# A change to a kernel

A Trainium2 kernel in Tile. Each change is traced through the code before it is run; then its result is given, and at the end why.

## The inputs

From the reference program:

~~~python
D_MODEL = 1024
BATCH = 1
SEQ = 1024
DEPTH = 1
N_MEM = 256
MIX_WIDTH = D_MODEL
POOL_WIDTH = MIX_WIDTH // 2
POOL_GROUPS = 4
POOL_GROUP_DIM = POOL_WIDTH // POOL_GROUPS
POOL_WINDOWS = (2, 4, 8, 16)
GLA_VALUE_WIDTH = MIX_WIDTH - POOL_WIDTH
GLA_KEY_WIDTH = GLA_VALUE_WIDTH // 2
GLA_HEADS = 4
GLA_DK = GLA_KEY_WIDTH // GLA_HEADS
GLA_DV = GLA_VALUE_WIDTH // GLA_HEADS
GLA_GATE_RANK = 16
GLA_GATE_NORMALIZER = 16.0
GLA_CHUNK = 64
OFF_Q = POOL_WIDTH
OFF_K = OFF_Q + GLA_KEY_WIDTH
OFF_V = OFF_K + GLA_KEY_WIDTH
OFF_G = OFF_V + GLA_VALUE_WIDTH
OFF_R = OFF_G + GLA_GATE_RANK
IN_PROJ_WIDTH = OFF_R + GLA_VALUE_WIDTH
XATTN_HEADS = 4
XATTN_HEAD_DIM = D_MODEL // XATTN_HEADS
D_FF = 2816
CONV_WIDTH = 3
EPS = 1e-6
kernel_name = 'hybrid_pool_gla_memxattn_convffn'
_drawn_inputs = setup_inputs
def setup_inputs(seed: int = 0) -> dict:
    key = jax.random.key(seed)
    ks = jax.random.split(key, 24)
    f32 = jnp.float32
    L = DEPTH
    def nrm(k, shape, scale):
        return jax.random.normal(k, shape, f32) * scale
    def gain(k, shape):
        return 1.0 + 0.05 * jax.random.normal(k, shape, f32)
    return {
        'x': jax.random.normal(ks[0], (BATCH, SEQ, D_MODEL), f32),
        'mem': jax.random.normal(ks[1], (BATCH, N_MEM, D_MODEL), f32),
        'norm_mix_w': gain(ks[2], (L, D_MODEL)),
        'w_in': nrm(ks[3], (L, D_MODEL, IN_PROJ_WIDTH), D_MODEL ** -0.5),
        'pool_w': nrm(ks[4], (L, POOL_GROUPS, POOL_GROUP_DIM, POOL_GROUP_DIM), POOL_GROUP_DIM ** -0.5),
        'pool_scale': 0.5 + 0.05 * jax.random.normal(ks[5], (L, POOL_WIDTH), f32),
        'gk_w2': nrm(ks[6], (L, GLA_GATE_RANK, GLA_KEY_WIDTH), GLA_GATE_RANK ** -0.5),
        'gk_b': nrm(ks[7], (L, GLA_KEY_WIDTH), 0.1),
        'gla_norm_w': gain(ks[8], (L, GLA_DV)),
        'w_out': nrm(ks[9], (L, MIX_WIDTH, D_MODEL), MIX_WIDTH ** -0.5),
        'norm_xattn_w': gain(ks[10], (L, D_MODEL)),
        'norm_mem_w': gain(ks[11], (L, D_MODEL)),
        'xattn_wq': nrm(ks[12], (L, D_MODEL, D_MODEL), D_MODEL ** -0.5),
        'xattn_wkv': nrm(ks[13], (L, D_MODEL, 2 * D_MODEL), D_MODEL ** -0.5),
        'xattn_wo': nrm(ks[14], (L, D_MODEL, D_MODEL), D_MODEL ** -0.5),
        'norm_ffn_w': gain(ks[15], (L, D_MODEL)),
        'ffn_w_up': nrm(ks[16], (L, D_MODEL, 2 * D_FF), D_MODEL ** -0.5),
        'ffn_conv_w': nrm(ks[17], (L, CONV_WIDTH, 2 * D_FF), CONV_WIDTH ** -0.5),
        'ffn_conv_b': nrm(ks[18], (L, 2 * D_FF), 0.01),
        'ffn_w_down': nrm(ks[19], (L, D_FF, D_MODEL), D_FF ** -0.5),
        'norm_final_w': gain(ks[20], (D_MODEL,)),
    }
def setup_inputs(seed=0):
    import zlib
    import numpy as np
    out = dict(_drawn_inputs(seed))
    spreads = {}
    factors = {'gk_b': 3.033,
     'norm_xattn_w': 8.0,
     'norm_mem_w': 7.453,
     'ffn_conv_b': 48.639,
     'norm_ffn_w': 8.0}
    for name, (base, spread) in spreads.items():
        noise = np.random.default_rng([zlib.crc32(name.encode()), seed]).standard_normal(out[name].shape)
        drawn = base * np.exp(spread * noise) if base else spread * noise
        out[name] = __import__('jax').numpy.asarray(drawn.astype(out[name].dtype))
    for name, factor in factors.items():
        out[name] = (out[name] * factor).astype(out[name].dtype)
    return out
~~~

## The kernel

This version passes the check below. Lines that stand in the diff are not repeated here, as marked.

~~~python
from contextlib import ExitStack
import concourse.bass as bass
import concourse.tile as tile
from concourse import mybir
from concourse.masks import make_identity
from concourse._compat import with_exitstack
F32 = mybir.dt.float32
F32R = mybir.dt.float32r
AF = mybir.ActivationFunctionType
ALU = mybir.AluOpType
AX = mybir.AxisListType
PSUM = bass.MemoryType.PSUM
P = 128
T = 1024
D = 1024
KT = D // P
TB = 512
NB = T // TB
M = 256
DFF = 2816
NF = DFF // P
EPS = 1e-6
WINDOWS = (2, 4, 8, 16)
HALO = 16
OFF_Q, OFF_K, OFF_V, OFF_R = 512, 768, 1024, 1552
class Pair:
    def __init__(self, hi, lo):
        self.hi, self.lo = hi, lo
    def __getitem__(self, idx):
        return Pair(self.hi[idx], self.lo[idx])
@with_exitstack
def hybrid_layer(ctx: ExitStack, tc: tile.TileContext, x, mem, norm_mix_w, w_in, pool_w, pool_scale,
                 gk_w2, gk_b, gla_norm_w, w_out, norm_xattn_w, norm_mem_w, wq, wkv, wo,
# ... lines 34 to 41 stand in the diff
    psA = psum.enter_context(tc.tile_pool(name="psA", bufs=5, space=PSUM))
    psB = psum.enter_context(tc.tile_pool(name="psB", bufs=3, space=PSUM))
    uid = [0]
    def nm(s):
        uid[0] += 1
        return f"{s}{uid[0]}"
    def f4(*shape):
        return big.tile([P, *shape], F32, tag="big", name=nm("f"))
    def r4(*shape):
        return big.tile([P, *shape], F32R, tag="big", name=nm("r"))
    def t2(n=528):
        return tmp.tile([P, n], F32, tag="tmp", name=nm("t"))
    def sc(n):
        return small.tile([P, n], F32, tag="small", name=nm("s"))
    def bankA():
        return psA.tile([P, 512], F32, tag="psA", name=nm("pa"))
    def bankB():
        return psB.tile([P, 512], F32, tag="psB", name=nm("pb"))
    def mm3(ps, l, r, start, stop):
        nc.tensor.matmul(ps, l.hi, r.hi, start=start, stop=False)
        nc.tensor.matmul(ps, l.hi, r.lo, start=False, stop=False)
        nc.tensor.matmul(ps, l.lo, r.hi, start=False, stop=stop)
    def split(dst, src, scale=None):
        if scale is None:
            nc.scalar.activation(dst.hi, src, AF.Copy)
            nc.vector.tensor_tensor(dst.lo, src, dst.hi.bitcast(F32), ALU.subtract)
        else:
            nc.scalar.activation(dst.hi, src, AF.Copy, scale=scale)
            nc.vector.scalar_tensor_tensor(dst.lo, src, scale, dst.hi.bitcast(F32), ALU.mult, ALU.subtract)
    def cols(src, c0):
        return src[:, c0:c0 + P].rearrange("(k p) c -> p k c", p=P), KT, P
    def rows(src, k0, nk, c0, n):
        return src[k0 * P:(k0 + nk) * P, c0:c0 + n].rearrange("(k p) c -> p k c", p=P), nk, n
# ... lines 75 to 97 stand in the diff
    plan = []
    def job(specs, gen):
        j = Job(specs, gen)
        ws.specs.extend(specs)
        plan.append(j)
        return j
    def step():
        if not plan or not plan[0].open:
            return None
        j = plan[0]
        if not hasattr(j.gen, "__next__"):
            j.gen = j.gen()
        for cost in j.gen:
            return cost
        j.done = True
        plan.pop(0)
        return 0.0
    def fill(us):
        while us > 0:
            c = step()
            if c is None:
                return
            us -= c
    def finish(j):
        while not j.done:
            plan[0].open = True
            step()
# ... lines 125 to 139 stand in the diff
    class Feat:
        def __init__(self, n, nk=KT):
            self.per = 1024 // n
            self.hi = [r4(self.per, n) for _ in range(nk // self.per)]
            self.lo = [r4(self.per, n) for _ in range(nk // self.per)]
        def k(self, k):
            return Pair(self.hi[k // self.per][:, k % self.per, :], self.lo[k // self.per][:, k % self.per, :])
        def put(self, k0, nk, c0, n, src, scale=None):
            for j in range(0, nk, self.per):
                m = min(self.per, nk)
# ... lines 150 to 176 stand in the diff
        for i in range(len(tiles)):
# ... lines 178 to 188 stand in the diff
    def vg_job(b):
        def gen():
            v = vv[b] = [f4(2, 512), f4(2, 512)]
            g = gl[b] = t2(64).rearrange("p (t c) -> p t c", t=4)
            for half in range(2):
                banks = [bankA() for _ in range(4)]
                yield from proj_tok([ps[:, 0:264] for ps in banks], hmix[b], KT, 4, 264)
                for i, ps in enumerate(banks):
                    vt = v[i // 2][:, i % 2, :]
                    if half == 0:
                        nc.scalar.activation(vt[:, 0:264], ps[:, 0:264], AF.Copy)
                    else:
                        nc.vector.tensor_copy(g[:, i, :], ps[:, 248:264])
                        nc.scalar.activation(vt[:, 264:512], ps[:, 0:248], AF.Copy)
        return job([rows(w_in, kc, 4, OFF_V + half * 264, 264) for half in range(2) for kc in (0, 4)], gen)
    def feat_job(src, c0, nf, h, evac, n=TB):
# ... lines 205 to 211 stand in the diff
        def evac(f, ps):
            if f == 0:
                dst[b] = f4(2, TB)
            nc.scalar.activation(dst[b][:, f, :], ps, AF.Copy)
        return feat_job(w_in, off, 2, lambda: hmix[b], evac)
    def r_job(b):
# ... lines 218 to 224 stand in the diff
        nc.tensor.matmul(ps, poolw[:, g, :], pooled[:, 0:TB], start=True, stop=True)
        split(mixs[b].k(g), ps, pscale(g))
    def pool_job(b):
        def gen():
# ... lines 229 to 235 stand in the diff
                if b + 1 < NB:
                    nc.vector.tensor_copy(phalo[:, g, :], pt[:, TB:])
                s, o = pt, 0
                for j in range(g + 1):
                    d = 1 << j
                    o += d
                    s2 = t2()
                    nc.vector.tensor_tensor(s2[:, o:], s[:, o:], s[:, o - d:TB + HALO - d], ALU.add)
                    s = s2
                pooled = s2 = t2()
                nc.vector.scalar_tensor_tensor(pooled[:, 0:TB], s[:, HALO:], 1.0 / w, pt[:, HALO:], ALU.mult,
                                               ALU.subtract)
                if b == 0:
                    nc.vector.tensor_tensor(pooled[:, 0:w], s[:, HALO:HALO + w], invcnt[:, 0:w], ALU.mult)
                    nc.vector.tensor_tensor(pooled[:, 0:w], pooled[:, 0:w], pt[:, HALO:HALO + w], ALU.subtract)
                if pend:
                    pool_mm(*pend)
                    yield 0.9
                pend = (b, g, pooled)
            yield from spare(5.0)
            pool_mm(*pend)
        return job([cols(w_in, g * P) for g in range(4)], gen)
    def spare(us):
# ... lines 259 to 276 stand in the diff
        if f == 0:
            att["K"] = Feat(M)
        att["K"].put(f, 1, 0, M, ps.unsqueeze(1))
    def vmem_gen():
        V = att["V"] = [Pair(r4(D), r4(D)) for _ in range(2)]
        for half in range(2):
            banks = [bankA() for _ in range(2)]
            yield from proj_tok(banks, att["m"], KT, 2, 512)
# ... lines 285 to 296 stand in the diff
    for b in range(NB):
        J["vg", b] = vg_job(b)
        J["k", b] = kq_job(b, OFF_K, kf)
# ... lines 300 to 324 stand in the diff
    nc.gpsimd.dma_start(out=rows_a[0:88, :], in_=conv_w[0:2, :].rearrange("w (f p) -> (w f) p", p=P))
    nc.gpsimd.dma_start(out=rows_b[0:44, :], in_=conv_w[2, :].rearrange("(f p) -> f p", p=P))
    nc.gpsimd.dma_start(out=rows_b[44:88, :], in_=conv_b.rearrange("(f p) -> f p", p=P))
    nc.gpsimd.dma_start(out=rows_b[88:92, :], in_=pool_scale.rearrange("(f p) -> f p", p=P))
    nc.gpsimd.dma_start(out=rows_b[92:93, :], in_=gla_norm_w.rearrange("(f p) -> f p", p=P))
    gkw = const.tile([17, 256], F32, name="gkw")
    nc.gpsimd.dma_start(out=gkw[0:16, :], in_=gk_w2)
    nc.gpsimd.dma_start(out=gkw[16:17, :], in_=gk_b.rearrange("(o c) -> o c", o=1))
    poolw = const.tile([P, 4, P], F32, name="poolw")
    nc.gpsimd.dma_start(out=poolw, in_=pool_w.rearrange("g c d -> c g d"))
    tm = const.tile([P, 130], F32, name="tm")
    nc.gpsimd.memset(tm, 0.0)
    nc.gpsimd.memset(tm[0:64, 0:64], -0.0625)
    nc.gpsimd.memset(tm[64:128, 64:128], 0.0625)
    nc.gpsimd.memset(tm[0:64, 128:129], 0.0625)
    nc.gpsimd.memset(tm[64:128, 129:130], 0.0625)
    nc.gpsimd.affine_select(out=tm[0:64, 0:64], in_=tm[0:64, 0:64], pattern=[[-1, 64]], compare_op=ALU.is_gt,
                            fill=0.0, base=0, channel_multiplier=1)
    nc.gpsimd.affine_select(out=tm[64:128, 64:128], in_=tm[64:128, 64:128], pattern=[[1, 64]],
                            compare_op=ALU.is_ge, fill=0.0, base=0, channel_multiplier=-1)
    invcnt = const.tile([P, 16], F32, name="invcnt")
    for t in range(16):
# ... lines 347 to 355 stand in the diff
    vec = const.tile([P, 181], F32, name="vec")
    def make_vec():
        ps = bankB()
        nc.tensor.transpose(ps[:, 0:88], rows_a[0:88, :], ident[0:88, 0:88])
        nc.tensor.transpose(ps[:, 88:181], rows_b[0:93, :], ident[0:93, 0:93])
        nc.vector.tensor_copy(vec, ps[:, 0:181])
    def cw(j, f):
        return vec[:, j * 44 + f:j * 44 + f + 1]
    def cb(f):
        return vec[:, 132 + f:133 + f]
    def pscale(g):
        return vec[:, 176 + g:177 + g]
    gnw = vec[:, 180:181]
    def gla(b):
        lg = f4(4, 256)
        ps = bankB()
        for i in range(4):
# ... lines 373 to 378 stand in the diff
                c = 2 * j + i
# ... lines 380 to 387 stand in the diff
        v, k, q = vv[b], kf[b], qf[b]
        pend = None
        for c in range(4):
            first = b == 0 and c == 0
            cs = slice(c * P, (c + 1) * P)
            vc = v[c // 2][:, c % 2, :]
            ps = bankB()
            gm = ps[:, 0:260].rearrange("p (h i) -> p h i", h=2)
            for hp in range(2):
                nc.tensor.matmul(gm[:, hp, :], lg[:, c, hp * P:(hp + 1) * P], tm, start=True, stop=True)
            e1 = t2(260).rearrange("p (h i) -> p h i", h=2)
            nc.scalar.activation(e1, gm, AF.Exp)
            kk = t2(512)
# ... lines 401 to 407 stand in the diff
                                               ALU.mult, ALU.mult)
            nc.vector.tensor_tensor(ks, ks, k[:, :, cs], ALU.mult)
            if not first:
                for hp in range(2):
                    nc.vector.tensor_scalar(state[:, hp, :], state[:, hp, :], e1[:, hp, P:P + 1], None, ALU.mult)
            if pend:
                pend()
            yield 3.0
            ps = bankB()
            for hp in range(2):
                nc.tensor.matmul(ps[:, hp * 256:(hp + 1) * 256], ks[:, hp, :],
                                 qs[:, hp, :, :].rearrange("p h i -> p (h i)"), start=True, stop=True)
            st = t2(512)
            nc.scalar.activation(st, ps, AF.Copy)
            st3 = st.rearrange("p (h i) -> p h i", h=4)
            nc.gpsimd.affine_select(out=st3, in_=st3, pattern=[[0, 4], [1, P]], compare_op=ALU.is_ge, fill=0.0,
                                    base=0, channel_multiplier=-1)
            ps = bankB()
            for hp in range(2):
                nc.tensor.transpose(ps[:, hp * P:(hp + 1) * P], ks[:, hp, :], ident)
            nc.scalar.activation(kt, ps[:, 0:256], AF.Copy)
            yield 2.5
            po = bankB()
            for h in range(4):
                hp, hh = h // 2, h % 2
                o = po[:, h * P:(h + 1) * P]
                nc.tensor.matmul(o, st3[:, h, :], vc[:, h * P:(h + 1) * P], start=True, stop=first)
                if not first:
                    nc.tensor.matmul(o, qs[:, hp, hh, :], state[:, hp, :], start=False, stop=True)
            if not (b == NB - 1 and c == 3):
                ps = bankB()
                kv = ps.rearrange("p (h e) -> p h e", h=2)
                for hp in range(2):
                    nc.tensor.matmul(kv[:, hp, :], kt[:, hp * P:(hp + 1) * P], vc[:, hp * 256:(hp + 1) * 256],
                                     start=True, stop=True)
                for hh in range(2):
                    ps_ = slice(64 * hh, 64 * hh + 64)
                    kvd = kv[ps_, :, hh * P:(hh + 1) * P]
                    if first:
                        nc.vector.tensor_copy(state[ps_, :, :], kvd)
                    else:
                        nc.vector.tensor_tensor(state[ps_, :, :], kvd, state[ps_, :, :], ALU.add)
                for hp in range(2):
                    nc.vector.tensor_scalar(state[:, hp, :], state[:, hp, :], e1[:, hp, P + 1:P + 2], None, ALU.mult)
            on = t2(512)
            on3 = on.rearrange("p (h e) -> p h e", h=4)
            po3 = po.rearrange("p (h e) -> p h e", h=4)
# ... lines 455 to 466 stand in the diff
                ps3 = ps.rearrange("p (h e) -> p h e", h=4)
                m = t2(512).rearrange("p (h e) -> p h e", h=4)
                for j in range(2):
                    nc.vector.scalar_tensor_tensor(m[:, 2 * j:2 * j + 2, :], ps3[:, 2 * j:2 * j + 2, :], gnw,
                                                   rr[b][j][:, :, cs], ALU.mult, ALU.mult)
                mixs[b].put(4, 4, c * P, P, m)
            pend = close
# ... lines 474 to 481 stand in the diff
    finish(J["q", 0])
# ... lines 483 to 489 stand in the diff
    mixs[1] = Feat(TB)
    allow(("r", 1), ("p", 1))
# ... lines 492 to 562 stand in the diff
    def wide():
        return psA.tile([P, T], F32, tag="psA2", name=nm("pw"))
    FP = 2
    gs = [None] * NF
    def conv(ps, f):
        c = f4(T)
        nc.scalar.activation(c, ps, AF.Identity, bias=cb(f), scale=cw(2, f))
        nc.vector.scalar_tensor_tensor(c[:, 1:], ps[:, 0:T - 1], cw(1, f), c[:, 1:], ALU.mult, ALU.add)
        nc.vector.scalar_tensor_tensor(c[:, 2:], ps[:, 0:T - 2], cw(0, f), c[:, 2:], ALU.mult, ALU.add)
# ... lines 572 to 605 stand in the diff
        return job([rows(w_down, part * FP, FP, half * 512, 512) for half in range(2)], gen)
    ups, downs = [], []
    for part in range(NF // FP):
# ... lines 609 to 626 stand in the diff
def kernel(**inputs):
    import numpy as _np
    import concourse.bacc as _bacc
    from concourse.bass_utils import run_bass_kernel_spmd as _run
    nc = _bacc.Bacc("TRN2", target_bir_lowering=False, num_devices=1)
    arrays, args = {}, []
    for name in _INS:
        a = _np.ascontiguousarray(inputs[name])
        if name != "norm_final_w":
            a = a.reshape(a.shape[1:])
        arrays[f"in_{name}_dram"] = a
        args.append(nc.dram_tensor(f"in_{name}_dram", a.shape, mybir.dt.from_np(a.dtype), kind="ExternalInput").ap())
    args.append(nc.dram_tensor("out_0_dram", (T, D), F32, kind="ExternalOutput").ap())
    with tile.TileContext(nc) as tc:
        hybrid_layer(tc, *args)
    r = _run(nc, [arrays], core_ids=[0])
    return r.results[0]["out_0_dram"].reshape(1, T, D)
~~~

## The check

Each version is built for the chip and then run in the instruction-level simulator with its race detector on. The run must end, and the outputs must be finite and agree with the reference within bounds. A version can fail by a data race, a semaphore race, a deadlock, NaN or inf, wrong values, a read of memory that it has not written, or a refusal by the build. The simulator fills memory that was never written with NaN and refuses most reads of bytes that still belong to an earlier tile. Tile gives a tile its slot at its first write; tiles of one tag take their slots in the order in which the code first writes them, while other ready work may be reordered; a deadlock over slots is found when the kernel is built.

## Change 1, to the kernel above

~~~diff
--- before.py
+++ after.py
@@ -34,8 +34,8 @@
                  norm_ffn_w, w_up, conv_w, conv_b, w_down, norm_final_w, out):
     nc = tc.nc
     const = ctx.enter_context(tc.tile_pool(name="const", bufs=1))
-    big = ctx.enter_context(tc.tile_pool(name="big", bufs=36))
-    wts = ctx.enter_context(tc.tile_pool(name="wts", bufs=3))
+    big = ctx.enter_context(tc.tile_pool(name="big", bufs=40))
+    wts = ctx.enter_context(tc.tile_pool(name="wts", bufs=4))
     tmp = ctx.enter_context(tc.tile_pool(name="tmp", bufs=6))
     small = ctx.enter_context(tc.tile_pool(name="small", bufs=8))
     psum = ExitStack()
@@ -75,23 +75,30 @@
     class Stream:
         AHEAD = 2
         def __init__(self):
-            self.specs, self.loaded, self.pos = [], [], 0
+            self.specs, self.units, self.pos, self.raw = [], [], 0, None
         def load(self, upto):
-            while len(self.loaded) < min(upto, len(self.specs)):
-                src, a, b = self.specs[len(self.loaded)]
-                raw = wts.tile([P, a, b], F32, tag="wraw", name=nm("wr"))
-                nc.sync.dma_start(out=raw, in_=src)
-                w = Pair(wts.tile([P, a, b], F32R, tag="whi", name=nm("wh")),
-                         wts.tile([P, a, b], F32R, tag="wlo", name=nm("wl")))
-                nc.scalar.activation(w.hi, raw, AF.Copy)
-                nc.vector.tensor_tensor(w.lo, raw, w.hi.bitcast(F32), ALU.subtract)
-                self.loaded.append(w)
+            while len(self.units) < min(upto, 2 * len(self.specs)):
+                src, a, b = self.specs[len(self.units) // 2]
+                half = len(self.units) % 2
+                if half == 0:
+                    self.raw = wts.tile([P, a, b], F32, tag="wraw", bufs=2, name=nm("wr"))
+                    dma(self.raw, src)
+                raw = self.raw[:, half * (a // 2):(half + 1) * (a // 2), :]
+                w = Pair(wts.tile([P, a // 2, b], F32R, tag="whi", name=nm("wh")),
+                         wts.tile([P, a // 2, b], F32R, tag="wlo", name=nm("wl")))
+                ia = nc.scalar.activation(w.hi, raw, AF.Copy)
+                ib = nc.vector.tensor_tensor(w.lo, raw, w.hi.bitcast(F32), ALU.subtract)
+                if starting:
+                    tc.keep_in_program_order(ia)
+                    tc.keep_in_program_order(ib)
+                self.units.append(w)
         def take(self, ahead=AHEAD):
             self.load(self.pos + 1 + ahead)
-            w, self.loaded[self.pos] = self.loaded[self.pos], None
+            w, self.units[self.pos] = self.units[self.pos], None
             self.pos += 1
             return w
     ws = Stream()
+    starting = [True]
     class Job:
         def __init__(self, specs, gen):
             self.specs, self.gen, self.done, self.open = specs, gen, False, False
@@ -125,15 +132,17 @@
     def weave(chain):
         for us in chain:
             fill(us)
-    def proj_feat(ps, w, h, n=TB):
+    def proj_feat(ps, h, n=TB):
         for k in range(KT):
-            mm3(ps, w[:, k, :], h.k(k), k == 0, k == KT - 1)
+            if k % 4 == 0:
+                w = ws.take()
+            mm3(ps, w[:, k % 4, :], h.k(k), k == 0, k == KT - 1)
             yield n * 3 / 2400
     def proj_tok(banks, feat, nk, step_k, n):
-        for kc in range(0, nk, step_k):
+        for kc in range(0, nk, step_k // 2):
             w = ws.take()
             for i, ps in enumerate(banks):
-                for kk in range(step_k):
+                for kk in range(step_k // 2):
                     a = feat.k(kc + kk)
                     mm3(ps, a[:, i * P:(i + 1) * P], w[:, kk, :], kc + kk == 0, kc + kk == nk - 1)
                     yield n * 3 / 2400
@@ -150,27 +159,44 @@
                 t, o = (k0 + j) // self.per, (k0 + j) % self.per
                 split(Pair(self.hi[t][:, o:o + m, c0:c0 + n], self.lo[t][:, o:o + m, c0:c0 + n]),
                       src[:, j:j + m, :], scale)
+    class Parts:
+        def __init__(self):
+            self.parts = []
+        def k(self, k):
+            return self.parts[k // 2].k(k % 2)
     ident = const.tile([P, P], F32, name="ident")
     make_identity(nc, ident)
     halfneg = const.tile([P, 4], F32, name="halfneg")
     nc.gpsimd.memset(halfneg, -0.5)
-    def bcast_row(src):
+    def dma(dst, src):
+        ins = nc.sync.dma_start(out=dst, in_=src)
+        if starting:
+            tc.keep_in_program_order(ins)
+    def bcast_row(src, q=nc.gpsimd):
         w = f4(D)
-        nc.gpsimd.dma_start(out=w, in_=src.partition_broadcast(P))
+        ins = q.dma_start(out=w, in_=src.partition_broadcast(P))
+        if starting:
+            tc.keep_in_program_order(ins)
         return w
     def load_x(t):
         xt = f4(D)
-        nc.sync.dma_start(out=xt, in_=x[t * P:(t + 1) * P, :])
+        dma(xt, x[t * P:(t + 1) * P, :])
         return xt
     def normed(xt, wb):
         y = f4(D)
         ss = sc(1)
         nc.scalar.activation(y, xt, AF.Square, accum_out=ss)
-        nc.vector.tensor_scalar(ss, ss, 1.0 / D, EPS, ALU.mult, ALU.add)
+        nc.gpsimd.tensor_scalar(ss, ss, 1.0 / D, EPS, ALU.mult, ALU.add)
         rs = sc(1)
         nc.gpsimd.tensor_tensor(rs, ss, halfneg[:, 0:1], ALU.pow)
         nc.vector.scalar_tensor_tensor(y, xt, rs, wb, ALU.mult, ALU.mult)
         return y
+    def put_T(xn, feat, c0):
+        for q in range(2):
+            ps = bankB()
+            for j in range(4):
+                nc.tensor.transpose(ps[:, j * P:(j + 1) * P], xn[:, (4 * q + j) * P:(4 * q + j + 1) * P], ident)
+            feat.put(4 * q, 4, c0, P, ps.rearrange("p (k c) -> p k c", k=4))
     def norm_feat(tiles, wb, feat):
         ahead = normed(tiles[0](), wb)
         yield 3.0
@@ -178,11 +204,7 @@
             xn = ahead
             if i + 1 < len(tiles):
                 ahead = normed(tiles[i + 1](), wb)
-            for q in range(2):
-                ps = bankB()
-                for j in range(4):
-                    nc.tensor.transpose(ps[:, j * P:(j + 1) * P], xn[:, (4 * q + j) * P:(4 * q + j + 1) * P], ident)
-                feat.put(4 * q, 4, i * P, P, ps.rearrange("p (k c) -> p k c", k=4))
+            put_T(xn, feat, i * P)
             yield 2.5
     hmix = [None, None]
     vv, gl, kf, qf, rr, mixs = ([None, None] for _ in range(6))
@@ -205,7 +227,7 @@
         def gen():
             for f in range(nf):
                 ps = bankA()
-                yield from proj_feat(ps[:, 0:n], ws.take(), h(), n)
+                yield from proj_feat(ps[:, 0:n], h(), n)
                 evac(f, ps[:, 0:n])
         return job([cols(src, c0 + f * P) for f in range(nf)], gen)
     def kq_job(b, off, dst):
@@ -218,7 +240,7 @@
         def evac(f, ps):
             if f == 0:
                 rr[b] = [f4(2, TB), f4(2, TB)]
-            nc.scalar.activation(rr[b][f // 2][:, f % 2, :], ps, AF.Silu)
+            nc.scalar.activation(rr[b][f // 2][:, f % 2, :], ps, AF.Copy)
         return feat_job(w_in, OFF_R, 4, lambda: hmix[b], evac)
     def pool_mm(b, g, pooled):
         ps = bankB()
@@ -229,7 +251,7 @@
             pend = None
             for g, w in enumerate(WINDOWS):
                 ps = bankA()
-                yield from proj_feat(ps, ws.take(), hmix[b])
+                yield from proj_feat(ps, hmix[b])
                 pt = t2()
                 nc.vector.tensor_copy(pt[:, 0:HALO], phalo[:, g, :])
                 nc.scalar.activation(pt[:, HALO:], ps, AF.Copy)
@@ -259,18 +281,18 @@
         return
         yield
     xres = [None] * 8
-    def tok_job(src, feat, b, reload=False):
+    def tok_job(src, feat, b, c0, n, reload=False):
+        sk = 1024 // n
         def gen():
+            banks = [bankA() for _ in range(4)]
+            yield from proj_tok([ps[:, 0:n] for ps in banks], feat(), KT, sk, n)
             if reload:
                 for i in range(4):
                     xres[4 * b + i] = load_x(4 * b + i)
-            for half in range(2):
-                banks = [bankA() for _ in range(4)]
-                yield from proj_tok(banks, feat(), KT, 2, 512)
-                for i in range(4):
-                    xr = xres[4 * b + i][:, half * 512:(half + 1) * 512]
-                    nc.vector.tensor_tensor(xr, banks[i], xr, ALU.add)
-        return job([rows(src, kc, 2, half * 512, 512) for half in range(2) for kc in range(0, KT, 2)], gen)
+            for i in range(4):
+                xr = xres[4 * b + i][:, c0:c0 + n]
+                nc.vector.tensor_tensor(xr, banks[i][:, 0:n], xr, ALU.add)
+        return job([rows(src, kc, sk, c0, n) for kc in range(0, KT, sk)], gen)
     mem_t = Pair(None, None)
     att = {}
     def kmem_evac(f, ps):
@@ -285,12 +307,12 @@
             for i in range(2):
                 split(V[i][:, half * 512:(half + 1) * 512], banks[i])
     hx, oo = [None, None], [None, None]
-    def q_job(b, hf):
+    def q_job(b, hd):
         def evac(f, ps):
             if f == 0:
-                att["q", b, hf] = Feat(TB, 4)
-            att["q", b, hf].put(f, 1, 0, TB, ps.unsqueeze(1), 0.0625)
-        return feat_job(wq, hf * 512, 4, lambda: hx[b], evac)
+                att["q", b, hd] = Feat(TB, 2)
+            att["q", b, hd].put(f, 1, 0, TB, ps.unsqueeze(1), 0.0625)
+        return feat_job(wq, hd * 256, 2, lambda: hx[b], evac)
     J = {}
     J["km"] = feat_job(wkv, 0, 8, lambda: att["m"], kmem_evac, M)
     J["vm"] = job([rows(wkv, kc, 2, D + half * 512, 512) for half in range(2) for kc in range(0, KT, 2)], vmem_gen)
@@ -300,25 +322,33 @@
         J["q", b] = kq_job(b, OFF_Q, qf)
         J["r", b] = r_job(b)
         J["p", b] = pool_job(b)
-        J["wout", b] = tok_job(w_out, lambda b=b: mixs[b], b, True)
-    for b in range(NB):
-        for hf in range(2):
-            J["xq", b, hf] = q_job(b, hf)
-    for b in range(NB):
-        J["wo", b] = tok_job(wo, lambda b=b: oo[b], b)
+        for c0 in (0, 512):
+            J["wout", b, c0] = tok_job(w_out, lambda b=b: mixs[b], b, c0, 512, c0 == 0)
+    for hd in range(4):
+        J["xq", 0, hd] = q_job(0, hd)
+    for hd in range(4):
+        J["xq", 1, hd] = q_job(1, hd)
+        J["wo", 0, hd] = tok_job(wo, lambda: oo[0], 0, hd * 256, 256)
+    for c0 in (0, 512):
+        J["wo", 1, c0] = tok_job(wo, lambda: oo[1], 1, c0, 512)
     def allow(*keys):
         for k in keys:
             J[k].open = True
     def load_m(i):
         mt = f4(D)
-        nc.scalar.dma_start(out=mt, in_=mem[i * P:(i + 1) * P, :])
+        dma(mt, mem[i * P:(i + 1) * P, :])
         return mt
-    mts = [load_m(i) for i in range(2)]
-    wb_mem = bcast_row(norm_mem_w)
+    mts = [load_m(0)]
+    wb_mem = bcast_row(norm_mem_w, nc.sync)
+    mts.append(load_m(1))
     att["m"] = Feat(M)
-    weave(norm_feat([lambda i=i: mts[i] for i in range(2)], wb_mem, att["m"]))
+    xn = [normed(mts[i], wb_mem) for i in range(2)]
     ws.load(2)
-    wb_mix = bcast_row(norm_mix_w)
+    put_T(xn[0], att["m"], 0)
+    put_T(xn[1], att["m"], P)
+    xts = [load_x(i) for i in range(2)]
+    wb_mix = bcast_row(norm_mix_w, nc.sync)
+    xts += [load_x(i) for i in range(2, 4)]
     hmix[0] = Feat(TB)
     rows_a = f4(P)
     rows_b = f4(P)
@@ -347,9 +377,8 @@
         nc.gpsimd.memset(invcnt[:, t:t + 1], 1.0 / (t + 1))
     glT = const.tile([17, TB], F32, name="glT")
     nc.gpsimd.memset(glT, 1.0)
-    qbd = [const.tile([P, 2, 2, P], F32, name=f"qbd{i}") for i in range(2)]
-    for i in range(2):
-        nc.gpsimd.memset(qbd[i], 0.0)
+    qbd = const.tile([P, 2, 2, P], F32, name="qbd")
+    nc.gpsimd.memset(qbd, 0.0)
     state = const.tile([P, 2, P], F32, name="state")
     phalo = const.tile([P, 4, HALO], F32, name="phalo")
     nc.gpsimd.memset(phalo, 0.0)
@@ -373,6 +402,7 @@
             nc.tensor.transpose(ps[0:16, i * P:(i + 1) * P], gl[b][:, i, :], ident)
         nc.vector.tensor_copy(glT[0:16, :], ps[0:16, :])
         yield 1.0
+        zs = []
         for j in range(2):
             ps = bankB()
             for i in range(2):
@@ -380,8 +410,12 @@
                 nc.tensor.matmul(ps[:, i * 256:(i + 1) * 256], glT[:, c * P:(c + 1) * P], gkw, start=True, stop=True)
             a = t2(512)
             nc.scalar.activation(a, ps, AF.Abs)
+            zs.append((ps, a))
+        for ps, a in zs:
             nc.scalar.activation(a, a, AF.Exp, scale=-1.0)
+        for ps, a in zs:
             nc.scalar.activation(a, a, AF.Ln, bias=1.0)
+        for j, (ps, a) in enumerate(zs):
             nc.vector.scalar_tensor_tensor(lg[:, 2 * j:2 * j + 2, :].rearrange("p t c -> p (t c)"), ps, 0.0, a,
                                            ALU.min, ALU.subtract)
         yield 5.0
@@ -401,7 +435,7 @@
             ks = kk[:, 0:256].rearrange("p (h i) -> p h i", h=2)
             kt = kk[:, 256:512]
             nc.scalar.activation(ks, gm[:, :, 0:P], AF.Exp, scale=-1.0)
-            qs = qbd[c % 2]
+            qs = qbd
             for hh in range(2):
                 ps_ = slice(64 * hh, 64 * hh + 64)
                 nc.vector.scalar_tensor_tensor(qs[ps_, :, hh, :], q[ps_, :, cs], 0.125, e1[ps_, :, 0:P],
@@ -455,12 +489,15 @@
             nc.scalar.activation(on, po, AF.Square)
             ss = sc(4)
             nc.vector.tensor_reduce(ss, on3, AX.X, ALU.add)
-            nc.vector.tensor_scalar(ss, ss, 1.0 / P, EPS, ALU.mult, ALU.add)
+            nc.gpsimd.tensor_scalar(ss, ss, 1.0 / P, EPS, ALU.mult, ALU.add)
             rs = sc(4)
             nc.gpsimd.tensor_tensor(rs, ss, halfneg, ALU.pow)
             nc.vector.tensor_tensor(on3, po3, rs.unsqueeze(2).broadcast_to([P, 4, P]), ALU.mult)
             def close(on3=on3, c=c, cs=cs):
                 finish(J["r", b])
+                if c == 0:
+                    for t in rr[b]:
+                        nc.scalar.activation(t, t, AF.Silu)
                 ps = bankB()
                 for h in range(4):
                     nc.tensor.transpose(ps[:, h * P:(h + 1) * P], on3[:, h, :], ident)
@@ -474,8 +511,9 @@
             yield 2.0
         yield 2.0
         pend()
+    starting.clear()
     allow("km", "vm")
-    weave(norm_feat([lambda i=i: load_x(i) for i in range(4)], wb_mix, hmix[0]))
+    weave(norm_feat([lambda i=i: xts[i] for i in range(4)], wb_mix, hmix[0]))
     make_vec()
     finish(J["vm"])
     mixs[0] = Feat(TB)
@@ -483,7 +521,7 @@
     allow(("r", 0), ("p", 0))
     weave(gla(0))
     finish(J["p", 0])
-    allow(("wout", 0))
+    allow(("wout", 0, 0), ("wout", 0, 512))
     hmix[1] = Feat(TB)
     weave(norm_feat([lambda i=i: load_x(4 + i) for i in range(4)], wb_mix, hmix[1]))
     finish(J["q", 1])
@@ -492,71 +530,72 @@
     wb_x = bcast_row(norm_xattn_w)
     weave(gla(1))
     finish(J["p", 1])
-    allow(("wout", 1))
+    allow(("wout", 1, 0), ("wout", 1, 512))
     hx[0] = Feat(TB)
     weave(norm_feat([lambda i=i: xres[i] for i in range(4)], wb_x, hx[0]))
-    finish(J["wout", 1])
-    def attend(b, hf):
-        if hf == 0:
-            oo[b] = Feat(TB)
-        o, q, K, V = oo[b], att["q", b, hf], att["K"], att["V"]
-        pT = Feat(TB, 4)
-        prs = {}
-        for i in range(5):
-            if i < 4:
-                ts_ = slice(i * P, (i + 1) * P)
-                ps = bankB()
-                for hh in range(2):
-                    for kk in range(2):
-                        mm3(ps[:, hh * M:(hh + 1) * M], q.k(2 * hh + kk)[:, ts_], K.k(4 * hf + 2 * hh + kk),
-                            kk == 0, kk == 1)
-                ps3 = ps.rearrange("p (h m) -> p h m", h=2)
-                mx = sc(2)
-                nc.vector.tensor_reduce(mx, ps3, AX.X, ALU.max, negate=True)
-                pr = prs[i] = t2(512)
-                sm = sc(2)
-                for hh in range(2):
-                    nc.scalar.activation(pr[:, hh * M:(hh + 1) * M], ps3[:, hh, :], AF.Exp,
-                                         bias=mx[:, hh:hh + 1], accum_out=sm[:, hh:hh + 1])
-                rc = sc(2)
-                nc.vector.reciprocal(rc, sm)
-                for hh in range(2):
-                    nc.vector.tensor_scalar(pr[:, hh * M:(hh + 1) * M], pr[:, hh * M:(hh + 1) * M],
-                                            rc[:, hh:hh + 1], None, ALU.mult)
-            yield 1.8
-            if i > 0:
-                ps = bankB()
-                for j in range(4):
-                    nc.tensor.transpose(ps[:, j * P:(j + 1) * P], prs[i - 1][:, j * P:(j + 1) * P], ident)
-                pT.put(0, 4, (i - 1) * P, P, ps.rearrange("p (j t) -> p j t", j=4))
-        yield 2.0
-        for hh in range(2):
-            for e in range(2):
-                f = 4 * hf + 2 * hh + e
-                ps = bankA()
-                for mc in range(2):
-                    mm3(ps, V[mc][:, f * P:(f + 1) * P], pT.k(2 * hh + mc), mc == 0, mc == 1)
-                o.put(f, 1, 0, TB, ps.unsqueeze(1))
+    def attend(b, hd):
+        q, K, V = att["q", b, hd], att["K"], att["V"]
+        if hd == 0:
+            oo[b] = Parts()
+        pT = Feat(TB, 2)
+        prs = []
+        for i in range(2):
+            ps = bankB()
+            for t in range(2):
+                ts_ = slice((2 * i + t) * P, (2 * i + t + 1) * P)
+                for kk in range(2):
+                    mm3(ps[:, t * M:(t + 1) * M], q.k(kk)[:, ts_], K.k(2 * hd + kk), kk == 0, kk == 1)
+            ps3 = ps.rearrange("p (t m) -> p t m", t=2)
+            mx = sc(2)
+            nc.vector.tensor_reduce(mx, ps3, AX.X, ALU.max, negate=True)
+            pr = t2(512)
+            sm = sc(2)
+            for t in range(2):
+                nc.scalar.activation(pr[:, t * M:(t + 1) * M], ps3[:, t, :], AF.Exp,
+                                     bias=mx[:, t:t + 1], accum_out=sm[:, t:t + 1])
+            rc = sc(2)
+            nc.vector.reciprocal(rc, sm)
+            for t in range(2):
+                nc.vector.tensor_scalar(pr[:, t * M:(t + 1) * M], pr[:, t * M:(t + 1) * M],
+                                        rc[:, t:t + 1], None, ALU.mult)
+            prs.append(pr)
+            yield 1.0 + i
+        for i in range(2):
+            ps = bankB()
+            for mc in range(2):
+                for t in range(2):
+                    nc.tensor.transpose(ps[:, (2 * mc + t) * P:(2 * mc + t + 1) * P],
+                                        prs[i][:, t * M + mc * P:t * M + (mc + 1) * P], ident)
+            pT.put(0, 2, 2 * i * P, 2 * P, ps.rearrange("p (j t) -> p j t", j=2))
+            yield 1.0 + i
+        o = Feat(TB, 2)
+        oo[b].parts.append(o)
+        for e in range(2):
+            f = 2 * hd + e
+            ps = bankA()
+            for mc in range(2):
+                mm3(ps, V[mc][:, f * P:(f + 1) * P], pT.k(mc), mc == 0, mc == 1)
+            o.put(e, 1, 0, TB, ps.unsqueeze(1))
+    finish(J["wout", 1, 512])
+    allow(("xq", 0, 0))
+    hx[1] = Feat(TB)
+    weave(norm_feat([lambda i=i: xres[4 + i] for i in range(4)], wb_x, hx[1]))
     finish(J["xq", 0, 0])
-    allow(("xq", 0, 1))
-    hx[1] = Feat(TB)
-    weave(attend(0, 0))
-    weave(norm_feat([lambda i=i: xres[4 + i] for i in range(4)], wb_x, hx[1]))
-    finish(J["xq", 0, 1])
-    allow(("xq", 1, 0))
-    weave(attend(0, 1))
-    finish(J["xq", 1, 0])
-    allow(("xq", 1, 1))
-    weave(attend(1, 0))
-    finish(J["xq", 1, 1])
-    allow(("wo", 0))
-    weave(attend(1, 1))
-    finish(J["wo", 0])
-    allow(("wo", 1))
+    for hd in range(4):
+        nxt = ("xq", 0, hd + 1) if hd < 3 else ("xq", 1, 0)
+        allow(nxt)
+        weave(attend(0, hd))
+        finish(J[nxt])
+    for hd in range(4):
+        finish(J["xq", 1, hd])
+        allow(("wo", 0, hd))
+        weave(attend(1, hd))
+    finish(J["wo", 0, 3])
+    allow(("wo", 1, 0), ("wo", 1, 512))
     wb_f = bcast_row(norm_ffn_w)
     H3 = [Feat(TB)]
     weave(norm_feat([lambda i=i: xres[i] for i in range(4)], wb_f, H3[0]))
-    finish(J["wo", 1])
+    finish(J["wo", 1, 512])
     psum.close()
     psA = ctx.enter_context(tc.tile_pool(name="psA2", bufs=2, space=PSUM))
     psB = ctx.enter_context(tc.tile_pool(name="psB2", bufs=4, space=PSUM))
@@ -572,34 +611,48 @@
         return c
     def up_job(f):
         def gen():
+            pw = [wide(), wide()]
+            u, c = [], []
+            order = [(i, b) for i in range(2) for b in range(NB)]
             if f == 0:
-                pw = [wide(), wide()]
-                w = [ws.take(), ws.take(0)]
-                for b in range(NB):
-                    for i in range(2):
-                        yield from proj_feat(pw[i][:, b * TB:(b + 1) * TB], w[i], H3[b])
-                cg, cv = conv(pw[0], 0), conv(pw[1], NF)
-            else:
-                c = []
-                for off in (0, NF):
-                    w, pw = ws.take(), wide()
-                    for b in range(NB):
-                        yield from proj_feat(pw[:, b * TB:(b + 1) * TB], w, H3[b])
-                    c.append(conv(pw, off + f))
-                cg, cv = c
+                order = [(i, b) for b in range(NB) for i in range(2)]
+            for i, b in order:
+                if b == 0:
+                    u.append([ws.take(0), ws.take(0 if f == 0 else ws.AHEAD)])
+                ps = pw[i][:, b * TB:(b + 1) * TB]
+                for k in range(KT):
+                    mm3(ps, u[i][k // 4][:, k % 4, :], H3[b].k(k), k == 0, k == KT - 1)
+                    yield 0.65
+                if b == NB - 1:
+                    c.append(conv(pw[i], i * NF + f))
+            cg, cv = c
             nc.scalar.activation(cg, cg, AF.Silu)
             nc.vector.tensor_tensor(cg, cg, cv, ALU.mult)
             gs[f] = Pair(r4(T), r4(T))
             split(gs[f], cg)
         return job([cols(w_up, (off + f) * P) for off in (0, NF)], gen)
+    def down_last(part):
+        def gen():
+            u = [ws.take(0) for _ in range(4)]
+            for t in range(8):
+                for half in range(2):
+                    ps = bankB()
+                    for i in range(FP):
+                        mm3(ps, gs[part * FP + i][:, t * P:(t + 1) * P], u[2 * half + i][:, 0, :],
+                            i == 0, i == FP - 1)
+                        yield 0.65
+                    xr = xres[t][:, half * 512:(half + 1) * 512]
+                    nc.vector.tensor_tensor(xr, ps, xr, ALU.add)
+                nc.sync.dma_start(out=out[t * P:(t + 1) * P, :], in_=normed(xres[t], wb_n))
+        return job([rows(w_down, part * FP, FP, half * 512, 512) for half in range(2)], gen)
     def down_job(part):
         def gen():
             for half in range(2):
-                w = ws.take()
+                u = [ws.take(0), ws.take()]
                 for t in range(8):
                     ps = bankB()
                     for i in range(FP):
-                        mm3(ps, gs[part * FP + i][:, t * P:(t + 1) * P], w[:, i, :], i == 0, i == FP - 1)
+                        mm3(ps, gs[part * FP + i][:, t * P:(t + 1) * P], u[i][:, 0, :], i == 0, i == FP - 1)
                         yield 0.65
                     xr = xres[t][:, half * 512:(half + 1) * 512]
                     nc.vector.tensor_tensor(xr, ps, xr, ALU.add)
@@ -609,18 +662,16 @@
         ups += [up_job(part * FP + i) for i in range(FP)]
         if part > 0:
             downs.append(down_job(part - 1))
-    downs.append(down_job(NF // FP - 1))
+    downs.append(down_last(NF // FP - 1))
     ws.load(ws.pos + 2)
     H3.append(Feat(TB))
     ups[0].open = True
     n3 = norm_feat([lambda i=i: xres[4 + i] for i in range(4)], wb_f, H3[1])
     for us in n3:
         fill(min(us, 2.0))
+    wb_n = bcast_row(norm_final_w)
     for j in list(plan):
         finish(j)
-    wb_n = bcast_row(norm_final_w)
-    for t in range(8):
-        nc.sync.dma_start(out=out[t * P:(t + 1) * P, :], in_=normed(xres[t], wb_n))
 _INS = ["x", "mem", "norm_mix_w", "w_in", "pool_w", "pool_scale", "gk_w2", "gk_b", "gla_norm_w", "w_out",
         "norm_xattn_w", "norm_mem_w", "xattn_wq", "xattn_wkv", "xattn_wo", "norm_ffn_w", "ffn_w_up",
         "ffn_conv_w", "ffn_conv_b", "ffn_w_down", "norm_final_w"]
~~~

### Trace

1. Hunks in order.
- Pools: `big` 36→40, `wts` 3→4 (`whi`, `wlo`), `wraw` at `bufs=2`.
- `Stream`: one raw DMA per spec, split into two half units; `starting` pins order.
- `proj_feat` takes a unit at k=0 and k=4; `proj_tok` steps by `step_k // 2`.
- New `Parts`, `dma`, `put_T`; the norm's `tensor_scalar` moves to GpSimd.
- `r_job` evacuates with Copy; Silu moves into `close`.
- `tok_job` covers one column range `c0:c0+n`; `q_job` covers one head.
- Job order: `xq,1,hd` alternates with `wo,0,hd`; prologue reordered.
- `qbd` becomes one tile; the gate activations are regrouped, holding two `psB` banks.
- `attend` per head; the schedule around it is rewritten, and `finish(J["wout", 1, 512])` moves below the `hx[0]` norm.
- `up_job`, `down_job`, `down_last` on units; `wb_n` is loaded earlier.

2. SBUF space. Do the new pools fit?
- A `big` slot is 4096 B: 36→40 adds 16384 B.
- The largest spec is `rows(w_in, kc, 4, ..., 264)`, 4×264×4 = 4224 B.
- Old `wts`: 3 tags × 3 × 4224 = 38016 B.
- New `wts`: `wraw` 2×4224 = 8448, plus `whi` and `wlo` 2×4×2112 = 16896, total 25344 B. That saves 12672 B.
- One `qbd` fewer saves 2048 B. Net growth is 1664 B.
- New total: `big` 163840, `wts` 25344, `tmp` 6×2112 = 12672, `small` 8 slots of at most a few dozen bytes. `const`: ident 512, gkw 1024, poolw 2048, tm 520, invcnt 64, glT 2048, qbd 2048, state 1024, phalo 256, vec 724, halfneg 16, about 10284.
- The sum is about 212270 B plus padding, against about 208 KiB. It fits by under 1 KiB; padding is the open risk.

3. Unit indexing. Do takes match specs?
- `cols` has a=8, so two units of 4 k-tiles; `proj_feat` takes two and uses `w[:, k % 4, :]`. This matches.
- `vg_job`: step_k=4, 4 takes per half, 2 specs per half giving 4 units of 2 rows.
- `tok_job` n=512: sk=2, 4 specs, 8 units of one row, `range(0, 8, 1)`. For n=256: sk=4, 2 specs, 4 units, `range(0, 8, 2)`. The counts agree.
- `down_job`: `u[i][:, 0, :]` is row tile `part*FP+i` of that half. `down_last`: `u[2*half+i]` follows spec order.

4. Unit slots. Can `whi`/`wlo` with 4 slots jam?
- `take()` loads up to pos+3, so three units ahead-inclusive are live in the projections.
- `up_job` f>0: `take(0)`, `take(2)` at p loads up to p+3. Live units are p..p+3, four slots. For i=1, units p+4 and p+5 reuse p and p+1, whose matmuls were all issued earlier. No cycle forms.
- f=0: four `take(0)` hold exactly four. `down_last` also holds four, and nothing follows in the stream.
- `wraw`: unit p+2 needs a new raw; the raw two back was fully split earlier in program order. That closes.

5. Names and prologue. `starting` and `dma` are defined before the first `ws.load(2)`. `mts`, `wb_mem` and `xts` are DMA-written before `normed` reads them. The GpSimd `tensor_scalar` has only SBUF operands, `ss` from `sc()`, so that engine's bar on PSUM does not touch it. The Trainium skill does not say what `keep_in_program_order` does; no finding rests on it.

6. Single `qbd`. Chunk c+1 writes `qs` only after chunk c's `po` matmuls in program order, and Tile tracks that write-after-read on one tile. Off-diagonal blocks keep the memset zero, since only `qs[ps_, :, hh, :]` is written. The `zs` loop holds two of three `psB` banks and two `tmp` slots, released by the final `scalar_tensor_tensor`. Silu runs at `c == 0` once per block, after `finish(J["r", b])`.

7. Are `xres[0..3]` complete when `hx[0]` is normed?
- Plan order is ..., p0, wout(0,0), wout(0,512), vg1, k1, q1.
- `finish(J["q", 1])` opens and drains everything ahead of q1, so both wout-0 jobs finish before that line returns. The `hx[0]` norm comes later.
- `finish(J["wout", 1, 512])` stands before the `hx[1]` norm, so `xres[4..7]` are loaded and added first.
- The reload in the `c0 == 0` job precedes its add and the `c0 == 512` job.

8. `attend` layout.
- Scores: `q.k(kk)[:, ts_]` against `K.k(2*hd+kk)` give 128 tokens × 256 columns, two tiles per bank, `start` on kk=0 for each sequential group. The second `start` clears bits only, after the first group has finished.
- Transposes land at column `(2*mc+t)*P`; the rearrange with j=2 gives [mc][t·128+token]. `put(0, 2, 2*i*P, 2*P)` writes both k rows of `Feat(TB, 2)` (per=2, one tile). For i=1 the tokens are 256..511.
- `Parts.k(k)` maps k=5 to part 2, row 1, which is f = 2·2+1. `put(e, 1, ...)` has m=min(2,1)=1. Correct.

9. Schedule of block 1. Plan: xq(1,0), wo(0,0), xq(1,1), wo(0,1), ...
- hd=0: xq(1,0) was finished by the first loop; `attend(1,0)` fills with wo(0,0), whose `oo[0]` has four parts.
- hd=1: `finish(xq,1,1)` drains wo(0,0) first, then writes `att["q",1,1]` before `attend` reads it.
- wo(0,hd) holds 4 of 5 `psA` banks while `attend` takes the fifth twice. The e=1 bank waits for the e=0 `put`, which depends only on earlier matmuls. No cycle.
- `finish(J["wo", 0, 3])` precedes the `H3[0]` norm, and `finish(J["wo", 1, 512])` precedes `H3[1]`.

10. `big` slot peak, against 40.
- During `gla(0)`: K 4, V 4, `wb_mix` 1, `hmix[0]` 8, v 2, kf 1, qf 1, rr 2, lg 1, `mixs[0]` 8 gives 32.
- During the `hmix[1]` norm: K, V 8, `wb_mix` 1, `mixs[0]` 8, `hmix[1]` 8, `xres` 4, x and y up to 4, and vg1 not yet open: about 33.
- During `gla(1)`: 8 + `xres` 4 + `hmix[1]` 8 + `mixs[1]` 8 + 7 + `wb_x` 1 = 36, plus `wb_mix` already released.
- Attention block 1: `xres` 8, K, V 8, `hx[1]` 8, `oo[0]` 8, `oo[1]` up to 6 before the last head, q 2, pT 2. At hd=2: `oo[1]` 4, q 2, pT 2, o 2 gives 42 with q counted, but q is released after the score matmuls, before pT is first written: 8+8+8+8+4+pT 2+o 2 = 40. At hd=3 `hx[1]` has no readers once xq(1,3) ends: during that job 32 + `oo[1]` 6 + q 2 = 40, and afterwards 8 slots free. `wb_x` is released after the `hx[1]` norm. By these counts the peak equals 40 exactly and fits with no margin.

11. FFN. `pw` takes both `psA2` slots; `conv` runs at b=1 after both halves are written. For f=0, `fill(min(us, 2.0))` spends about 2×5 µs, roughly 17 to 20 steps of 0.65. The b=0 work is 16 steps. Each fill of 2.0 runs 4 steps, five fills give 20, but the fifth fill comes after the last `put_T`; after four fills 16 steps are done. So the first read of `H3[1]` follows its last write. `wb_n` is assigned before `down_last` first runs, and each `xres[t]` gets both halves before `normed`.

12. Weighing. No certain fault was found. The riskiest access is `H3[1].k(k)` in `up_job(0)`, closed by the order list `[(i, b) for b in range(NB) for i in range(2)]` and the 16-step count. The `big` count of 40 and the SBUF margin under 1 KiB come next, as a build deadlock or refusal. The forecast is a pass.

Verdict before the run: it passes the check (chance of passing: 66 in 100).

### Result

The version passed the check.

## Why change 1 passed

A near version read memory that it had not written, or went out of bounds:

~~~text
RuntimeError: Attempt to read data for sbuf tensor r1130_5911 (id: 884) accessed memory that's potentially conflicting with
  - r846_4258 (line 53, id: 672)
~~~

From that version to this one:

~~~diff
--- before.py
+++ after.py
@@ -49,6 +49,4 @@
         return big.tile([P, *shape], F32, tag="big", name=nm("f"))
     def r4(*shape):
-        if uid[0]==1129:
-            import traceback; traceback.print_stack(limit=6)
         return big.tile([P, *shape], F32R, tag="big", name=nm("r"))
     def t2(n=528):
@@ -615,13 +613,17 @@
         def gen():
             pw = [wide(), wide()]
-            c = []
-            for i, off in enumerate((0, NF)):
-                u = [ws.take(0), ws.take()]
-                for b in range(NB):
-                    ps = pw[i][:, b * TB:(b + 1) * TB]
-                    for k in range(KT):
-                        mm3(ps, u[k // 4][:, k % 4, :], H3[b].k(k), k == 0, k == KT - 1)
-                        yield 0.65
-                c.append(conv(pw[i], off + f))
+            u, c = [], []
+            order = [(i, b) for i in range(2) for b in range(NB)]
+            if f == 0:
+                order = [(i, b) for b in range(NB) for i in range(2)]
+            for i, b in order:
+                if b == 0:
+                    u.append([ws.take(0), ws.take(0 if f == 0 else ws.AHEAD)])
+                ps = pw[i][:, b * TB:(b + 1) * TB]
+                for k in range(KT):
+                    mm3(ps, u[i][k // 4][:, k % 4, :], H3[b].k(k), k == 0, k == KT - 1)
+                    yield 0.65
+                if b == NB - 1:
+                    c.append(conv(pw[i], i * NF + f))
             cg, cv = c
             nc.scalar.activation(cg, cg, AF.Silu)
~~~

The tightest place is the first read of `H3[1]` in `up_job(0)`, a job whose steps are issued while `norm_feat` is still writing that tile. The rule comes from the code and the message. Tile orders a read only after writes traced before it, and the simulator refuses most reads of bytes that still belong to an earlier tile.

`norm_feat` yields five times, once before any `put_T` and once after each of the four. Each `fill(min(us, 2.0))` runs 4 steps of 0.65. The line `order = [(i, b) for b in range(NB) for i in range(2)]` for `f == 0` puts 16 steps on `H3[0]` first. Step 17, the first read of `H3[1]`, therefore falls in the fifth fill, after the last `put_T`.

The near version looped `i` outside and `b` inside for every `f`. Its step 9, in the third fill, read all 512 columns of `H3[1].k(0)` after only two `put_T` calls, so columns 256..511 were unwritten. The message names two `r4` tiles: `r1130` is the first hi tile of `H3[1]`, since 1129 `nm` calls precede `H3.append(Feat(TB))`, and `r846` is the earlier tile whose bytes the read met. The original kernel was protected by its own `if f == 0:` branch with `b` outermost. On a chip that read would likely give stale values (not run).

The trace in hindsight. Step 11 decided it: 16 steps on `H3[0]`, with four fills of 4 steps before the last `put_T`.

Step 10 is false in "8+8+8+8+4+pT 2+o 2 = 40" and "32 + `oo[1]` 6 + q 2 = 40". Both counts are 38. K has `per` = 4, so its first hi/lo pair has no reader after `attend(1, 1)`. A count of 40 arises in block 0, which the step skipped. When xq(0,3) first writes q during `attend(0, 2)`, the count is 32 + `oo[0]` 4 + pT 2 + q 2. Step 1 is false in saying that `finish(J["wout", 1, 512])` moves below the `hx[0]` norm: `finish(J["wout", 1])` already stood below that norm, and the call only moved past the definition of `attend`.

The result settles the open doubts on SBUF padding (step 2) and on `big` slots: the build accepted both.

To carry over. When a job is woven by cost budgets into a generator that is still filling a tile the job reads, count the steps per `fill` and check that the first read is traced after the last write. Recount after any change to the job's loop order or step cost.
